# A change to a kernel

A Trainium2 kernel in raw Bass. Each change is traced through the code before it is run; then its result is given, and at the end why.

## The inputs

From the reference program:

~~~python
D_MODEL = 2048
BATCH = 1
SEQ = 512
DEPTH = 1
CHUNK = 64
N_MEM = 256
RMS_EPS = 1e-5
NEG_INF = -1e30
A_HEAD_DIM = 64
A_WIDTH = D_MODEL // 4
A_HEADS = A_WIDTH // A_HEAD_DIM
A_PREV_CHUNKS = 8
A_MAX_REL = 128
B_HEAD_DIM = 64
B_WIDTH = D_MODEL // 2
B_HEADS = B_WIDTH // B_HEAD_DIM
B_LORA_W = 64
B_LORA_A = 64
B_LORA_V = 32
B_LORA_G = 160
B_GN_EPS = 64e-5
C_HEAD_DIM = 64
C_WIDTH = D_MODEL // 4
C_HEADS = C_WIDTH // C_HEAD_DIM
C_KV_HEADS = 2
C_KV_WIDTH = C_KV_HEADS * C_HEAD_DIM
C_WINDOW = 128
C_PREV_CHUNKS = C_WINDOW // CHUNK - 1
T5_BUCKETS = 32
T5_MAX_DIST = 128
MIX_WIDTH = A_WIDTH + B_WIDTH + C_WIDTH
X_HEADS = 4
X_HEAD_DIM = 128
X_WIDTH = X_HEADS * X_HEAD_DIM
D_FF = 4 * D_MODEL
B_SHIFT_SIZES = (B_WIDTH, B_WIDTH, B_WIDTH, B_LORA_W, B_LORA_A, B_LORA_G)
B_SHIFT_WIDTH = sum(B_SHIFT_SIZES)
B_SHIFT_SPLITS = [int(i) for i in np.cumsum(B_SHIFT_SIZES)[:-1]]
B_OFF = 3 * A_WIDTH
C_OFF = B_OFF + B_SHIFT_WIDTH
~~~

The reference program's inputs, by name, type and shape:

~~~text
x: float32 [1, 512, 2048]
mem: float32 [1, 256, 2048]
norm_mix: float32 [1, 2048]
w_in: float32 [1, 2048, 5664]
w_vres_down: float32 [0, 2048, 32]
w_out: float32 [1, 2048, 2048]
a_rel_bias: float32 [1, 257, 8]
rwkv_mu: float32 [1, 3360]
rwkv_mu_vres: float32 [0, 32]
rwkv_w0: float32 [1, 1024]
rwkv_w_up: float32 [1, 64, 1024]
rwkv_a0: float32 [1, 1024]
rwkv_a_up: float32 [1, 64, 1024]
rwkv_v0: float32 [0, 1024]
rwkv_v_up: float32 [0, 32, 1024]
rwkv_g_up: float32 [1, 160, 1024]
rwkv_k_k: float32 [1, 1024]
rwkv_k_a: float32 [1, 1024]
rwkv_r_k: float32 [1, 16, 64]
rwkv_ln_w: float32 [1, 1024]
rwkv_ln_b: float32 [1, 1024]
c_sinks: float32 [1, 8]
t5_bias: float32 [32, 8]
norm_x: float32 [1, 2048]
norm_mem: float32 [1, 2048]
x_wq: float32 [1, 2048, 512]
x_wk: float32 [1, 2048, 512]
x_wv: float32 [1, 2048, 512]
x_wo: float32 [1, 512, 2048]
norm_mlp: float32 [1, 2048]
mlp_w1: float32 [1, 2048, 8192]
mlp_w2: float32 [1, 8192, 2048]
norm_final: float32 [2048]
~~~

## The kernel

This version passes the check below. Parts that the changes do not touch are left out, as marked.

~~~python
from contextlib import ExitStack
import numpy as np
import concourse.bass as bass
from concourse import mybir
F32 = mybir.dt.float32
F32R = mybir.dt.float32r
ALU = mybir.AluOpType
ACT = mybir.ActivationFunctionType
P = 128
SEQ, D, N_MEM, D_FF = 512, 2048, 256, 8192
TT = SEQ // P
KT = D // P
L = 64
NC = SEQ // L
PAIRS = 8
# ... lines 16 to 39 left out
MU_R, MU_K, MU_V, W0, A0, K_K, K_A, R_K, N_PRM = range(9)
HALF_W0, HALF_A0, ONE_MINUS_KA = range(3)
LEVELS = [2, 4, 8, 16, 32]
def hybrid_layer(nc, x, x_turned, mem_turned, gains, w_lora, w_pairs, w_rest, pair_prm, fin_prm, gup_tail, lora_mu,
                 a_line, c_line, sinks, norm_final, out):
    top = ExitStack()
    with top:
        def alloc(stack):
            return lambda name, shape, dt=F32: stack.enter_context(nc.sbuf_tensor(name, shape, dt))
        def sem(name):
            return top.enter_context(nc.semaphore(name))
# ... lines 51 to 63 left out
        ps = top.enter_context(nc.psum_tensor("ps", [P, 8, 512], F32))
        scr_y = nc.dram_tensor("scr_y", (PAIRS, P, SEQ), F32).ap()
# ... lines 66 to 68 left out
        x_t = s1("x_t", [P, KT, SEQ])
        x_sq = s1("x_sq", [P, 4, SEQ])
        x_sum = s1("x_sum", [P, SEQ])
# ... lines 72 to 98 stand in the diff
        bonus_v = s2("bonus_v", [P, 3, SEQ])
        bonv = [bonus_v[:, i, :] for i in range(3)]
        m128 = bonus_v[:, :, :].rearrange("p a b -> p (a b)")[:, 0:10 * P].rearrange("p (i n) -> p i n", n=P)
# ... lines 102 to 130 left out
        lay3.close()
        s = {n: sem(n) for n in """
            rq_ready sq_ready sum_ready row_mm row_mean row_root row_ready in_done memt_in gain_in line_in prm_in fprm_in lmu_in consts ones_set zeroed pool_step
# ... lines 134 to 143 stand in the diff
            relu_done mid_hi_done mid_done out_ready out_stored
            """.split()}
        xt_in = [sem(f"xt_in{u}") for u in range(UNITS)]
        w_landed = [sem(f"w_landed{i}") for i in range(RAW)]
        def part(c):
            return slice(c * L, (c + 1) * L)
        HALF = (slice(0, L), slice(L, P))
        def chunks(buf):
            return buf[:, :].rearrange("p (c t) -> p c t", c=NC)
        def bank(b):
# ... lines 154 to 161 stand in the diff
            return 2 * {"lora": LORA_W, "pair": PAIR_W, "rest": REST_W}[kind]
        def in_slot(buf, n):
            first = n % SPL_IN * 2 * PAIR_W
            return buf[:, first:first + width_of("lora" if n < UNITS else "pair")]
# ... lines 166 to 237 left out
        def _(pool):
            steps = [0]
            def step(ins):
                steps[0] += 1
                ins.then_inc(s["pool_step"], 1)
                pool.wait_ge(s["pool_step"], steps[0])
# ... lines 244 to 249 left out
            pool.dma_start(prm[:, :], pair_prm[0]).then_inc(s["prm_in"], 16)
            pool.dma_start(fprm[:, :], fin_prm[0]).then_inc(s["fprm_in"], 16)
            pool.dma_start(gup2[96:P, :], gup_tail[0]).then_inc(s["fprm_in"], 16)
# ... lines 253 to 271 left out
            for i, b in enumerate(LEVELS):
                level(m128[:, 5 + i, :], b, False)
            for dst, src in ((mk_up, 0), (mk_upi, 1), (mk_lo, 2), (mk_1, 3), (mk_1T, 4)):
                for hf in HALF:
                    step(nc.gpsimd.tensor_copy(dst[hf, :], m128[hf, src, hf]))
            for i in range(len(LEVELS)):
                for hf in HALF:
# ... lines 279 to 284 stand in the diff
                step(nc.gpsimd.memset(ones2[hf, hf], 1.0))
                step(nc.gpsimd.memset(mean2[hf, hf], 1.0 / L))
            step(nc.gpsimd.memset(rm[:, :], 1.0))
            step(nc.gpsimd.memset(chunks(rm)[:, :, 0:1], 0.0))
            for i in range(3):
                step(nc.gpsimd.memset(pad[i][:, 0:1], 0.0))
            step(nc.gpsimd.memset(g_pad[:, :, 0:1], 1.0))
            pool.sem_inc(s["consts"], 1)
            for g in range(G_C, G_IN):
                (q, elem), _, (f, fin) = stages(g)
                if elem and q < PAIRS - 1:
                    pool.wait_ge(s["bon_ev"], q + 1)
# ... lines 297 to 302 stand in the diff
                    step(nc.gpsimd.tensor_tensor(yc[:, :], yc[:, :], bonv[f % 3][:, :], ALU.add))
                    pool.wait_ge(s["gate_ev"], f + 1)
                    nc.gpsimd.tensor_tensor(yc[:, :], yc[:, :], gs[:, :], ALU.mult).then_inc(s["y_fin"], 1)
                    pool.wait_ge(s["y_fin"], f + 1)
                    pool.dma_start(scr_y[f], yc[:, :]).then_inc(s["y_stored"], 16)
                    if f < PAIRS - 1:
                        pool.dma_start(fprm[:, :], fin_prm[f + 1]).then_inc(s["fprm_in"], 16)
                        pool.dma_start(gup2[96:P, :], gup_tail[f + 1]).then_inc(s["fprm_in"], 16)
                if g == G_IN - 1:
                    pool.wait_ge(s["y_stored"], 16 * PAIRS)
# ... lines 313 to 322 left out
            pool.dma_start(sink[:, :], sinks.to_broadcast([P, 8])).then_inc(s["sink_in"], 16)
            for t in range(8):
# ... lines 325 to 329 left out
                for half in range(2):
# ... lines 331 to 337 left out
                    if n == 5:
                        pool.wait_ge(s["y_lo"], PAIRS)
# ... lines 340 to 357 left out
        def _(act):
            def copy(dst, src, scale=1.0):
                return nc.scalar.activation(dst, src, ACT.Copy, scale=scale)
# ... lines 361 to 391 left out
            def squared(j, kt, dst, src):
                if kt >= 4:
                    act.wait_ge(s["sum_ready"], KT * j + kt - 3)
                nc.scalar.activation(dst[:, kt % 4, :], src[:, kt, :], ACT.Square).then_inc(s["sq_ready"], 1)
# ... lines 396 to 398 left out
            def turned_hi(k, nb, gidx, tile):
                for kt in range(4 * nb, 4 * nb + 4):
                    act.wait_ge(s["tr_mm"], KT * (k - 2) + kt + 1)
                    copy(tile(kt), bank(turn_bank(k, kt)), scale=gain[:, gidx, kt:kt + 1]).then_inc(s["norm_hi"], 1)
# ... lines 403 to 413 left out
            def position(p, g):
                (q, elem), _, (f, fin) = stages(g)
                par = q % 2
# ... lines 417 to 421 left out
                if g == G_IN - 1 and p == 23:
                    row_root(1, mem_row, 3, N_MEM)
# ... lines 424 to 433 stand in the diff
                    nc.scalar.activation(pad[0][:, 1:1 + SEQ], kk_[:, :], ACT.Square,
                                         scale=col(prm, K_K)).then_inc(s["sq_k"], 1)
# ... lines 436 to 453 stand in the diff
                if p == 7 and fin:
                    act.wait_ge(s["var_eps"], f + 1)
# ... lines 456 to 472 stand in the diff
                        x_hi(n)
                    if n < UNITS * G_IN:
# ... lines 475 to 480 left out
                    if g == 1 and u == 0:
                        act.wait_ge(s["lora_shift"], 1)
                        nc.scalar.activation(lora[0:L, 0, :], lora[0:L, 0, :], ACT.Tanh).then_inc(s["lora_act"], 1)
# ... lines 484 to 494 stand in the diff
            def att_step(st):
                n = st - 2
                if 0 <= n < N_UNITS_ATT:
# ... lines 498 to 501 left out
                    copy(att_pT[:, n % 2, 0:keys], ps[:, 6, 0:keys]).then_inc(s["pT_ev"], 1)
                n = st - 3
                if n >= 0 and n % 8 == 7:
                    t = n // 8
                    act.wait_ge(s["o_mm"], n + 1)
                    copy(act_hi[:, t if t < 4 else t + 8, :], bank(7)).then_inc(s["o_hi"], 1)
# ... lines 508 to 519 left out
            for g in range(G_XK, G_XQ):
                for u in range(UNITS):
                    v = UNITS * (g - G_XK) + u
                    hi_next(g, u)
                    if v < TT:
                        act.wait_ge(s["vt_mm"], v + 1)
                        copy(vt[:, v, :], ps[:, 6:8, :].rearrange("p a b -> p (a b)")[:, 0:640]).then_inc(s["vt_ev"], 1)
                    if 4 <= v < 4 + PAIRS:
                        act.wait_ge(s["y_landed"], 16 * PAIRS)
                        copy(act_hi[:, v, :], y_in[:, v - 4, :]).then_inc(s["y_hi"], 1)
# ... lines 530 to 549 left out
            for st in range(16 + 3):
                n = st
                if n < 16:
# ... lines 553 to 555 left out
                    nc.scalar.activation(x_p[:, n % 4, :], x_s[:, n % 2, :], ACT.Exp, bias=x_c[:, n % 4, 1:2],
                                         scale=rq[:, 0, n % 4:n % 4 + 1],
# ... lines 558 to 608 left out
        def _(dve):
# ... lines 610 to 624 left out
            def inverse_rms(k, tiles, parts):
# ... lines 626 to 631 left out
                dve.drain()
            def summed(j, kt, total, sq):
# ... lines 634 to 636 left out
                else:
                    dve.wait_ge(s["sum_ready"], KT * j + kt)
                    V.tensor_tensor(total, total, sq[:, kt % 4, :], ALU.add).then_inc(s["sum_ready"], 1)
            def row_mean(j, row, b, n):
                dve.wait_ge(s["row_mm"], j + 1)
                V.tensor_scalar(row, ps[:, b, 0:n], 1.0 / D, RMS_EPS, ALU.mult, ALU.add).then_inc(s["row_mean"], 1)
# ... lines 643 to 645 left out
            def gained_lo(k, kt, gidx, dst_hi, dst_lo, src):
                dve.wait_ge(s["norm_hi"], KT * k + kt + 1)
                V.scalar_tensor_tensor(dst_lo[:, kt, :], src[:, kt, :], gain[:, gidx, kt:kt + 1],
                                       dst_hi[:, kt, :].bitcast(F32), ALU.mult, ALU.subtract).then_inc(s["norm_lo"], 1)
# ... lines 650 to 653 left out
            def turned_lo(k, nb, gidx, tile_hi, tile_lo):
                for kt in range(4 * nb, 4 * nb + 4):
                    dve.wait_ge(s["norm_hi"], KT * k + kt + 1)
                    V.scalar_tensor_tensor(tile_lo(kt), bank(turn_bank(k, kt)), gain[:, gidx, kt:kt + 1],
                                           tile_hi(kt).bitcast(F32), ALU.mult, ALU.subtract).then_inc(s["norm_lo"], 1)
# ... lines 659 to 664 left out
            for n in range(1, SPL_IN - 1):
                x_lo(n)
# ... lines 667 to 672 stand in the diff
            mem_hi = mid_hi[:, :, :].rearrange("p a (b n) -> p (a b) n", n=N_MEM)
            mem_lo = mid_lo[:, :, :].rearrange("p a (b n) -> p (a b) n", n=N_MEM)
            def position(p, g):
                (q, elem), _, (f, fin) = stages(g)
                par = q % 2
                LV = len(LEVELS)
# ... lines 679 to 687 left out
                if p == 0 and elem:
                    dve.wait_ge(s["prm_in"], 16 * (q + 1))
                    V.tensor_scalar(prm2[:, 0:2], prm[:, W0:W0 + 2], 0.5, None, ALU.mult)
                    V.tensor_scalar(prm2[:, 2:3], ka_col, -1.0, 1.0, ALU.mult, ALU.add).then_inc(s["small_prm"], 1)
                    dve.wait_ge(s["in_evac"], 3 * (q + G_PAIR + 1))
                    for dst, src in zip((rr, kk_, vv), pad):
                        V.tensor_tensor(dst[:, :], src[:, 0:SEQ], src[:, 1:1 + SEQ], ALU.subtract)
                if p == 1 and elem:
                    dve.drain()
                    for i, (dst, src) in enumerate(zip((rr, kk_, vv), pad)):
# ... lines 698 to 708 stand in the diff
                    dve.wait_ge(s["za_ev"], q + 1)
                    V.tensor_scalar(aa[:, :], aa[:, :], 0.5, 0.5, ALU.mult, ALU.add)
                if p == 3 and elem:
                    dve.drain()
                    V.tensor_tensor_scan(cs[:, :], rm[:, :], sg[:, :], 0.0, ALU.mult, ALU.add).then_inc(s["cum_ready"], 1)
# ... lines 714 to 720 stand in the diff
                if p == 5 and elem:
                    dve.drain()
                    V.tensor_tensor(kp[:, :], kp[:, :], kk_[:, :], ALU.mult)
                if p == 6 and elem:
                    dve.drain()
# ... lines 726 to 732 stand in the diff
                    dve.wait_ge(s["ss_sqrt"], q + 1)
                    V.reciprocal(T2[:, 0:SEQ // 2], T2[:, 0:SEQ // 2])
                if p == 8 and elem:
                    V.reciprocal(T2[:, SEQ // 2:], T2[:, SEQ // 2:])
                    dve.drain()
                    V.scalar_tensor_tensor(kkn[:, :], kk_[:, :], kk_col, T2, ALU.mult, ALU.mult)
                if p == 8 and elem:
                    dve.drain()
                    V.scalar_tensor_tensor(chunks(aT[par]), chunks(kkn), -1.0, g_pad[:, :, 0:L],
                                           ALU.mult, ALU.mult).then_inc(s["ab_ready"], 1)
                if p == 9 and elem:
# ... lines 744 to 769 stand in the diff
                                    ALU.add).then_inc(s["inv_init"], 1)
                if p == 13 and fin:
                    dve.wait_ge(s["var_sqrt"], f + 1)
                    V.reciprocal(ysq[:, :], ysq[:, :]).then_inc(s["rstd_ready"], 1)
# ... lines 774 to 790 stand in the diff
                else:
                    dve.wait_ge(s["w_used"], UNITS * (g + 1))
                if m == 0:
                    if g == 0:
                        dve.wait_ge(s["row_ready"], 1)
                    elif g == 1:
# ... lines 797 to 799 left out
                    else:
                        dve.wait_ge(s["bon_ev"], g - G_PAIR)
# ... lines 802 to 805 left out
            for g in range(G_IN):
                _, (c, chain), _ = stages(g)
                for u in range(UNITS):
# ... lines 809 to 819 left out
                    if g == 1 and u == 0:
# ... lines 821 to 825 left out
                        dve.drain()
# ... lines 827 to 830 left out
                    if g == 1 and u == 1:
                        dve.wait_ge(s["lora_act"], 2)
                        V.tensor_scalar(lora[:, 1:3, :], lora[:, 1:3, :], 0.5, 0.5, ALU.mult,
                                        ALU.add).then_inc(s["lora_act"], 1)
                    if chain and u:
# ... lines 836 to 850 stand in the diff
            lo(UNITS * G_IN, 0, rest_slot(w_lo, 0), rest_slot(w_hi, 0))
            def att_step(st):
                n = st - 1
                if 0 <= n < N_UNITS_ATT:
                    kind, keys = unit_of(n)[0], unit_of(n)[5]
                    dve.wait_ge(s["p_exp"], n + 1)
                    if kind == "C":
                        V.tensor_tensor(att_c[:, n % 4, 2:3], att_c[:, n % 4, 2:3], att_c[:, n % 4, 3:4], ALU.add)
                        dve.drain()
                    V.reciprocal(att_c[:, n % 4, 0:1], att_c[:, n % 4, 2:3])
                    dve.drain()
# ... lines 862 to 864 left out
                if n < N_UNITS_ATT:
                    kind, t, half, i, key0, keys = unit_of(n)
                    hd = n // 4
                    dve.wait_ge(s["sc_mm"], n + 1)
                    dve.wait_ge(s["bias_ready"], hd + 1)
# ... lines 870 to 941 left out
            for st in range(16 + 3):
                n = st
                if n < 16:
# ... lines 945 to 947 left out
                    V.tensor_tensor_reduce(out=x_s[:, n % 2, :], in0=ps[:, n % 2, 0:N_MEM], in1=x_zero[:, :],
                                           scale=1.0, scalar=-3e38, op0=ALU.add, op1=ALU.max,
# ... lines 950 to 1001 left out
            dve.drain()
# ... lines 1003 to 1008 left out
        def _(pe):
            mm = nc.tensor.matmul
# ... lines 1011 to 1014 left out
            def row_of_sums(j, total, n):
                pe.wait_ge(s["ones_set"], 1)
                pe.wait_ge(s["sum_ready"], KT * (j + 1))
                mm(ps[:, 3, 0:n], ones[:, :], total, start=True, stop=True).then_inc(s["row_mm"], 1)
# ... lines 1019 to 1024 left out
            def both(dst, lhsT, rhs, start, stop):
                for hf in HALF:
                    last = mm(dst[hf], lhsT[hf], rhs[hf], start=start, stop=stop)
                return last
            def grams(b, lhsT, rhs):
# ... lines 1030 to 1038 stand in the diff
            def position(p, g):
                (q, elem), _, (f, fin) = stages(g)
                par = q % 2
                if g == 0 and p == 18:
                    row_of_sums(0, x_sum[:, :], SEQ)
                if g == G_IN - 1 and p == 21:
                    pe.wait_ge(s["var_eps"], PAIRS)
                    row_of_sums(1, mem_sum, N_MEM)
                if p == 0 and elem:
                    pe.wait_ge(s["prm_in"], 16 * (q + 1))
                    pe.wait_ge(s["lora_act"], 3)
# ... lines 1050 to 1133 stand in the diff
            def chain_u(c, u):
                par = c % 2
# ... lines 1136 to 1160 stand in the diff
                for u in range(UNITS):
                    pe.wait_ge(s["w_split"], UNITS * g + u + 1)
# ... lines 1163 to 1197 left out
            def att_step(st):
                n = st
                if n < N_UNITS_ATT:
# ... lines 1201 to 1207 left out
                    hf = HALF[half]
# ... lines 1209 to 1359 left out
def kernel(x, mem, norm_mix, w_in, w_vres_down, w_out, a_rel_bias, rwkv_mu, rwkv_mu_vres, rwkv_w0, rwkv_w_up, rwkv_a0,
# ... lines 1361 to 1374 left out
    pair_of = [np.concatenate([wi[:, b_off + j * b_w + p * P:b_off + j * b_w + (p + 1) * P] for j in range(3)], axis=1)
# ... lines 1376 to 1394 left out
    prm = np.stack([v.reshape(PAIRS, P) for v in vecs], axis=2)
    wa_up = np.concatenate([arr(rwkv_w_up)[0], arr(rwkv_a_up)[0]], axis=0).reshape(P, PAIRS, P).transpose(1, 0, 2)
    g_up = arr(rwkv_g_up)[0].reshape(160, PAIRS, P).transpose(1, 0, 2)
    fin = np.stack([arr(rwkv_ln_w)[0].reshape(PAIRS, P), arr(rwkv_ln_b)[0].reshape(PAIRS, P)], axis=2)
# ... lines 1399 to 1421 left out
~~~

## The check

Each version is built for the chip and then run in the instruction-level simulator with its race detector on. The run must end, and the outputs must be finite and agree with the reference within bounds. A version can fail by a data race, a semaphore race, a deadlock, NaN or inf, wrong values, a read of memory that it has not written, or a refusal by the build. The simulator fills memory that was never written with NaN and refuses most reads of bytes that still belong to an earlier tile.

## Change 1, to the kernel above

~~~diff
--- before.py
+++ after.py
@@ -72,27 +72,29 @@
         lay1.close()
         s2 = alloc(lay2)
         rr, kk_, vv = s2("r_s", [P, SEQ]), s2("k_s", [P, SEQ]), s2("v_s", [P, SEQ])
-        sg, aa, cs = s2("sig_w", [P, SEQ]), s2("a_gate", [P, SEQ]), s2("cum_sig", [P, SEQ])
+        sg, cs = s2("sig_w", [P, SEQ]), s2("cum_sig", [P, SEQ])
+        keys_b = s2("keys_b", [P, NC, 2, L])
         g_inv = s2("g_inv", [P, SEQ])
-        kkn, kp, kk_dec = s2("kk_norm", [P, SEQ]), s2("k_mod", [P, SEQ]), s2("k_dec", [P, SEQ])
-        m_ab, m_abT = s2("m_ab", [P, SEQ]), s2("m_abT", [P, SEQ])
-        inv, t_lev = s2("inv", [P, SEQ]), s2("t_level", [P, SEQ])
-        yb, yc, ysq, gs = s2("y_raw", [P, SEQ]), s2("y_cent", [P, SEQ]), s2("y_sq", [P, SEQ]), s2("gate", [P, SEQ])
+        kkn, kp = s2("kk_norm", [P, SEQ]), s2("k_mod", [P, SEQ])
+        m_ab = s2("m_ab", [P, SEQ])
+        aa, inv, t_lev = m_ab, cs, sg
+        ysq, gs = s2("y_sq", [P, SEQ]), s2("gate", [P, SEQ])
         two = lambda name: [s2(f"{name}{i}", [P, SEQ]) for i in range(2)]
-        rT, aT, b_tok, k_tok, v_tok = two("r_dec"), two("a_dec"), two("b_tok"), two("k_tok"), two("v_tok")
-        makT, mrbT = two("makT"), two("mrbT")
+        rT, aT, invT, yy = two("r_dec"), two("a_dec"), two("invT"), two("y_cent")
+        pair_of = lambda name: [s2(f"{name}{i}", [P, 2, SEQ]) for i in range(2)]
+        m_a, m_r = pair_of("gram_a"), pair_of("gram_r")
         rms_row, ones = s2("rms_row", [P, SEQ]), s2("ones", [P, P])
-        mrkT, invT = two("mrkT"), two("invT")
+        tok, uv = pair_of("tok_bk"), pair_of("uv")
         g_pad = s2("g_pad", [P, NC, L + 1])
         g_last = s2("g_last", [P, 2, NC])
-        z_s, u_s = s2("z_s", [P, L]), s2("u_s", [P, L])
+        z_s = s2("z_s", [P, L])
         st_s, st_g = s2("state", [P, 2, L]), s2("state_decayed", [P, L])
         prm, prm2 = s2("prm", [P, N_PRM + P]), s2("prm2", [P, 3])
         fprm, gup2 = s2("fprm", [P, 2 + P]), s2("gup2", [P, P])
         lora = s2("lora", [P, 3, SEQ])
         lmu = s2("lora_mu", [P, 3])
         rm = s2("restart", [P, SEQ])
-        eye2, ones2, mean2 = s2("eye2", [P, L]), s2("ones2", [P, P]), s2("mean2", [P, P])
+        eye2, cen2, ones2, mean2 = s2("eye2", [P, L]), s2("center2", [P, L]), s2("ones2", [P, P]), s2("mean2", [P, P])
         mk_up, mk_upi, mk_lo, mk_1, mk_1T = (s2(n, [P, L]) for n in ("mk_up", "mk_upi", "mk_lo", "mk_1", "mk_1T"))
         mk_lev = s2("mk_lev", [P, len(LEVELS), L])
         pad = [s2(f"pad{i}", [P, 1 + SEQ]) for i in range(3)]
@@ -134,10 +136,10 @@
             ssq_act ssq_dve ms_ready rms_sqrt tr_mm norm_hi norm_lo
             w_hi_done w_split w_used in_evac lora_shift lora_act
             small_prm shifted zw_mm za_mm zw_ev za_ev sq_k ss_mm ss_max ss_sqrt cum_ready g_ready e_ready bon_in bon_mm bon_ev
-            vtok_mm vtok_ev ktok_mm ktok_ev btok_mm btok_ev ab_ready kt_ready bt_ready
-            mak_mm mak_ev mrk_mm mrk_ev mrb_mm mrb_ev mab_mm mabT_mm mab_ev mabT_ev inv_init
+            vtok_mm vtok_ev tok_mm tok_ev ab_ready kt_ready bt_ready
+            gram_a_mm gram_a_ev gram_r_mm gram_r_ev mab_mm mab_ev inv_init
             t_mm t_ev x_mm x_ev xT_mm xT_ev
-            z_mm z_ev u_mm u_ev s_mm s_ev y_mm y_ev mean_mm yc_ready ysq_ready var_mm var_eps var_sqrt rstd_ready gate_mm gate_ev y_fin y_stored
+            z_mm z_ev u_mm u_ev sy_mm y_ev ysq_ready var_mm var_eps var_sqrt rstd_ready gate_mm gate_ev y_fin y_stored
             qkv_stored v_in y_landed y_hi y_lo vt_mm vt_ev qk_in bias_in bias_ready sink_in
             sc_mm sc_max sc_neg p_exp p_ready pT_mm pT_ev o_mm o_hi o_lo
             h_in gout_in bank_evac xs_mm xs_max xs_neg xp_exp xp_ready xpT_mm xpT_ev xo_mm xo_hi xo_lo xvt_mm xvt_ev
@@ -154,8 +156,16 @@
             return ps[:, b, :]
         def falling(v):
             return v[:, ::-1]
-        def over_chunks(m):
-            return m.rearrange("p (o t) -> p o t", o=1).to_broadcast([P, NC, L])
+        def over_chunks(m, n=NC):
+            return m.rearrange("p (o t) -> p o t", o=1).to_broadcast([m.shape[0], n, L])
+        B_TOK, B_W, B_A, B_CHAIN = 3, 5, 6, 7
+        def b_part(hd):
+            return keys_b[HALF[hd], :, hd, :]
+        def k_part(hd):
+            return keys_b[HALF[hd], :, 1 - hd, :]
+        def stack_of(hd):
+            own, other = HALF[hd], HALF[1 - hd]
+            return own, other
         def col(buf, i):
             return buf[:, i:i + 1]
         def width_of(kind):
@@ -279,6 +289,7 @@
                     step(nc.gpsimd.tensor_copy(mk_lev[hf, i, :], m128[hf, 5 + i, hf]))
             for hf in HALF:
                 step(nc.gpsimd.tensor_copy(eye2[hf, :], ident[hf, hf]))
+            step(nc.gpsimd.tensor_scalar(cen2[:, :], eye2[:, :], 1.0, -1.0 / L, ALU.mult, ALU.add))
             step(nc.gpsimd.memset(ones2[:, :], 0.0))
             step(nc.gpsimd.memset(mean2[:, :], 0.0))
             for hf in HALF:
@@ -297,6 +308,7 @@
                     pool.dma_start(prm[:, :], pair_prm[q + 1]).then_inc(s["prm_in"], 16)
                 if fin:
                     pool.wait_ge(s["rstd_ready"], f + 1)
+                    yc = yy[f % 2]
                     step(nc.gpsimd.tensor_tensor(yc[:, :], yc[:, :], ysq[:, :], ALU.mult))
                     pool.wait_ge(s["fprm_in"], 32 * (f + 1))
                     step(nc.gpsimd.tensor_scalar(yc[:, :], yc[:, :], col(fprm, 0), col(fprm, 1), ALU.mult, ALU.add))
@@ -424,10 +436,10 @@
                 if p == 0 and elem:
                     act.wait_ge(s["small_prm"], q + 1)
                     act.wait_ge(s["zw_mm"], q + 1)
-                    nc.scalar.activation(sg[:, :], bank(4), ACT.Tanh, scale=0.5,
+                    nc.scalar.activation(sg[:, :], bank(B_W), ACT.Tanh, scale=0.5,
                                          bias=col(prm2, HALF_W0)).then_inc(s["zw_ev"], 1)
                     act.wait_ge(s["za_mm"], q + 1)
-                    nc.scalar.activation(aa[:, :], bank(5), ACT.Tanh, scale=0.5,
+                    nc.scalar.activation(aa[:, :], bank(B_A), ACT.Tanh, scale=0.5,
                                          bias=col(prm2, HALF_A0)).then_inc(s["za_ev"], 1)
                 if p == 2 and elem:
                     act.wait_ge(s["shifted"], q + 1)
@@ -436,18 +448,21 @@
                 if p == 3 and fin:
                     if f:
                         act.wait_ge(s["y_fin"], f)
-                    act.wait_ge(s["yc_ready"], f + 1)
-                    nc.scalar.activation(ysq[:, :], yc[:, :], ACT.Square).then_inc(s["ysq_ready"], 1)
+                    act.wait_ge(s["y_ev"], NC * (f + 1))
+                    nc.scalar.activation(ysq[:, :], yy[f % 2][:, :], ACT.Square).then_inc(s["ysq_ready"], 1)
                 if p == 3 and elem:
                     act.wait_ge(s["vtok_mm"], q + 1)
-                    copy(v_tok[par][:, :], bank(3)).then_inc(s["vtok_ev"], 1)
+                    for hd in range(2):
+                        own, other = stack_of(hd)
+                        last = copy(uv[par][other, hd, :], ps[other, B_TOK, :])
+                    last.then_inc(s["vtok_ev"], 1)
                 if p == 4 and elem:
                     act.wait_ge(s["cum_ready"], q + 1)
                     nc.scalar.activation(g_pad[:, :, 1:1 + L], chunks(cs), ACT.Exp, scale=-LOGW).then_inc(s["g_ready"], 1)
                     nc.scalar.activation(g_inv[:, :], cs[:, :], ACT.Exp, scale=LOGW).then_inc(s["g_ready"], 1)
                 if p == 5 and fin:
                     act.wait_ge(s["gate_mm"], f + 1)
-                    copy(gs[:, :], bank(5)).then_inc(s["gate_ev"], 1)
+                    copy(gs[:, :], bank(B_A)).then_inc(s["gate_ev"], 1)
                 if p == 6 and elem:
                     act.wait_ge(s["ss_max"], q + 1)
                     nc.scalar.activation(pad[1][:, 1:1 + SEQ], pad[1][:, 1:1 + SEQ], ACT.Sqrt).then_inc(s["ss_sqrt"], 1)
@@ -456,17 +471,12 @@
                     nc.scalar.activation(ysq[:, :], ysq[:, :], ACT.Sqrt).then_inc(s["var_sqrt"], 1)
                 if p == 7 and elem:
                     load_tables(ACT.Exp)
-                if p == 9 and elem:
-                    act.wait_ge(s["ktok_mm"], q + 1)
-                    copy(k_tok[par][:, :], bank(3)).then_inc(s["ktok_ev"], 1)
                 if p == 13 and elem:
-                    act.wait_ge(s["btok_mm"], q + 1)
-                    copy(b_tok[par][:, :], bank(3)).then_inc(s["btok_ev"], 1)
+                    act.wait_ge(s["tok_mm"], q + 1)
+                    copy(tok[par][:, :, :].rearrange("p h n -> p (h n)"),
+                         ps[:, B_TOK:B_TOK + 2, :].rearrange("p b n -> p (b n)")).then_inc(s["tok_ev"], 1)
             for g in range(G_IN):
                 _, (c, chain), (f, fin) = stages(g)
-                if fin:
-                    act.wait_ge(s["y_mm"], f + 1)
-                    copy(yb[:, :], bank(7)).then_inc(s["y_ev"], 1)
                 for u in range(UNITS):
                     n = UNITS * g + u + SPL_IN - 1
                     if n < UNITS:
@@ -484,11 +494,13 @@
                         nc.scalar.activation(lora[:, 1:3, :], lora[:, 1:3, :], ACT.Tanh, scale=0.5).then_inc(s["lora_act"], 1)
                     if chain:
                         act.wait_ge(s["z_mm"], NC * c + u + 1)
-                        copy(z_s[:, :], ps[:, 6, 0:L]).then_inc(s["z_ev"], 1)
+                        copy(z_s[:, :], ps[:, B_CHAIN, 0:L]).then_inc(s["z_ev"], 1)
                     position(3 * u, g)
                     if chain:
                         act.wait_ge(s["u_mm"], NC * c + u + 1)
-                        copy(u_s[:, :], ps[:, 6, L:2 * L]).then_inc(s["u_ev"], 1)
+                        for hd, hf in enumerate(HALF):
+                            last = copy(uv[c % 2][hf, hd, part(u)], ps[hf, B_CHAIN, L:2 * L])
+                        last.then_inc(s["u_ev"], 1)
                     position(3 * u + 1, g)
                     position(3 * u + 2, g)
             hi(0, UNITS * G_IN // RAW + 1, rest_slot(w_hi, 0), UNITS * G_IN)
@@ -667,6 +679,10 @@
                 lo_in(n)
             T1, T2 = pad[0][:, 1:1 + SEQ], pad[1][:, 1:1 + SEQ]
             ka_col, rk_col, kk_col = col(prm, K_A), col(prm, R_K), col(prm, K_K)
+            def masked_pair(dst, b, m):
+                return V.tensor_tensor(dst[:, :, :].rearrange("p h (c t) -> p (h c) t", t=L),
+                                       ps[:, b:b + 2, :].rearrange("p h (c t) -> p (h c) t", t=L),
+                                       over_chunks(m, 2 * NC), ALU.mult)
             def masked(dst, b, m):
                 return V.tensor_tensor(chunks(dst), ps[:, b, :].rearrange("p (c t) -> p c t", c=NC),
                                        over_chunks(m), ALU.mult)
@@ -698,11 +714,6 @@
                         last = V.scalar_tensor_tensor(dst[:, :], dst[:, :], col(prm, MU_R + i), src[:, 1:1 + SEQ],
                                                       ALU.mult, ALU.add)
                     last.then_inc(s["shifted"], 1)
-                if p == 2 and fin:
-                    dve.wait_ge(s["mean_mm"], f + 1)
-                    if f:
-                        dve.wait_ge(s["y_stored"], 16 * f)
-                    V.tensor_tensor(yc[:, :], yb[:, :], bank(3), ALU.subtract).then_inc(s["yc_ready"], 1)
                 if p == 2 and elem:
                     dve.wait_ge(s["zw_ev"], q + 1)
                     V.tensor_scalar(sg[:, :], sg[:, :], 0.5, 0.5, ALU.mult, ALU.add)
@@ -714,7 +725,7 @@
                     V.tensor_scalar(kp[:, :], aa[:, :], ka_col, prm2[:, 2:3], ALU.mult, ALU.add)
                 if p == 5 and elem:
                     dve.wait_ge(s["ss_mm"], q + 1)
-                    V.tensor_scalar(T2, bank(4), 1e-24, None, ALU.max).then_inc(s["ss_max"], 1)
+                    V.tensor_scalar(T2, bank(B_W), 1e-24, None, ALU.max).then_inc(s["ss_max"], 1)
                 if p == 5 and fin:
                     dve.wait_ge(s["var_mm"], f + 1)
                     V.tensor_scalar(ysq[:, :], bank(3), GN_EPS, None, ALU.add).then_inc(s["var_eps"], 1)
@@ -726,7 +737,9 @@
                     V.scalar_tensor_tensor(T1, rr[:, :], rk_col, kp[:, :], ALU.mult, ALU.mult).then_inc(s["bon_in"], 1)
                 if p == 6 and elem:
                     dve.wait_ge(s["g_ready"], 2 * (q + 1))
-                    V.tensor_tensor(kk_dec[:, :], kp[:, :], g_inv[:, :], ALU.mult).then_inc(s["kt_ready"], 1)
+                    for hd, hf in enumerate(HALF):
+                        last = V.tensor_tensor(k_part(hd), chunks(kp)[hf], chunks(g_inv)[hf], ALU.mult)
+                    last.then_inc(s["kt_ready"], 1)
                     V.tensor_tensor(chunks(rT[par]), chunks(rr), g_pad[:, :, 1:1 + L], ALU.mult)
                     V.tensor_copy(g_last[:, par, :], g_pad[:, :, L:L + 1].rearrange("p c o -> p (c o)"))
                 if p == 7 and elem:
@@ -744,26 +757,26 @@
                     V.tensor_tensor(aa[:, :], aa[:, :], kkn[:, :], ALU.mult)
                 if p == 10 and elem:
                     dve.drain()
-                    V.tensor_tensor(aa[:, :], aa[:, :], g_inv[:, :], ALU.mult).then_inc(s["bt_ready"], 1)
+                    for hd, hf in enumerate(HALF):
+                        last = V.tensor_tensor(b_part(hd), chunks(aa)[hf], chunks(g_inv)[hf], ALU.mult)
+                    last.then_inc(s["bt_ready"], 1)
                 if p == 10 and elem:
                     dve.wait_ge(s["bon_mm"], q + 1)
                     if q >= 3:
                         dve.wait_ge(s["y_fin"], q - 2)
-                    V.tensor_tensor(bonv[q % 3][:, :], bank(5), vv[:, :], ALU.mult).then_inc(s["bon_ev"], 1)
+                    V.tensor_tensor(bonv[q % 3][:, :], bank(B_A), vv[:, :], ALU.mult).then_inc(s["bon_ev"], 1)
                 if p == 11 and elem:
-                    dve.wait_ge(s["mak_mm"], q + 1)
-                    masked(makT[par], 4, mk_up[:, :]).then_inc(s["mak_ev"], 1)
-                    dve.wait_ge(s["mrk_mm"], q + 1)
-                    masked(mrkT[par], 5, mk_upi[:, :]).then_inc(s["mrk_ev"], 1)
+                    dve.wait_ge(s["gram_a_mm"], q + 1)
+                    masked_pair(m_a[par], B_W, mk_up[:, :]).then_inc(s["gram_a_ev"], 1)
                 if p == 12 and elem:
                     dve.wait_ge(s["mab_mm"], q + 1)
-                    masked(m_ab, 4, mk_lo[:, :]).then_inc(s["mab_ev"], 1)
-                    dve.wait_ge(s["mabT_mm"], q + 1)
-                    masked(m_abT, 5, mk_up[:, :]).then_inc(s["mabT_ev"], 1)
+                    masked(m_ab, B_TOK, mk_lo[:, :]).then_inc(s["mab_ev"], 1)
                 if p == 13 and elem:
                     dve.drain()
                     V.tensor_tensor(chunks(inv), chunks(m_ab), over_chunks(mk_1[:, :]), ALU.mult)
-                    V.tensor_tensor(chunks(invT[par]), chunks(m_abT), over_chunks(mk_1T[:, :]), ALU.mult)
+                    for hd, hf in enumerate(HALF):
+                        V.tensor_tensor(chunks(invT[par])[hf], m_a[par][hf, hd, :].rearrange("p (c t) -> p c t", t=L),
+                                        over_chunks(mk_1T[hf, :]), ALU.mult)
                     dve.drain()
                     V.tensor_tensor(chunks(inv), chunks(inv), over_chunks(eye2[:, :]), ALU.add)
                     V.tensor_tensor(chunks(invT[par]), chunks(invT[par]), over_chunks(eye2[:, :]),
@@ -774,17 +787,17 @@
                 if p >= 14 and p % 2 == 0 and elem:
                     lv = (p - 14) // 2
                     dve.wait_ge(s["t_mm"], LV * q + lv + 1)
-                    masked(t_lev, 4, mk_lev[:, lv, :]).then_inc(s["t_ev"], 1)
+                    masked(t_lev, B_W, mk_lev[:, lv, :]).then_inc(s["t_ev"], 1)
                     if lv == 0:
-                        dve.wait_ge(s["mrb_mm"], q + 1)
-                        masked(mrbT[par], 3, mk_upi[:, :]).then_inc(s["mrb_ev"], 1)
+                        dve.wait_ge(s["gram_r_mm"], q + 1)
+                        masked_pair(m_r[par], B_TOK, mk_upi[:, :]).then_inc(s["gram_r_ev"], 1)
                 if p >= 15 and p % 2 == 1 and elem:
                     lv = (p - 15) // 2
                     if lv < LV - 1:
                         dve.wait_ge(s["x_mm"], (LV - 1) * q + lv + 1)
-                        V.tensor_tensor(inv[:, :], inv[:, :], bank(5), ALU.add).then_inc(s["x_ev"], 1)
+                        V.tensor_tensor(inv[:, :], inv[:, :], bank(B_A), ALU.add).then_inc(s["x_ev"], 1)
                     dve.wait_ge(s["xT_mm"], LV * q + lv + 1)
-                    V.tensor_tensor(invT[par][:, :], invT[par][:, :], bank(3), ALU.add).then_inc(s["xT_ev"], 1)
+                    V.tensor_tensor(invT[par][:, :], invT[par][:, :], bank(B_TOK), ALU.add).then_inc(s["xT_ev"], 1)
             def evacuate(g, m):
                 if m < 2:
                     dve.wait_ge(s["in_done"], 2 * g + m + 1)
@@ -836,15 +849,19 @@
                         dve.drain()
                         V.tensor_scalar(st_g[:, :], st_s[:, u % 2, :], g_last[:, c % 2, u:u + 1], None, ALU.mult)
                     for third in range(3):
-                        if chain and third == 2 and u < NC - 1:
-                            dve.wait_ge(s["s_mm"], (NC - 1) * c + u + 1)
-                            dst, gl = st_s[:, (u + 1) % 2, :], g_last[:, c % 2, u:u + 1]
-                            if u == 0:
-                                V.tensor_scalar(dst, ps[:, 6, 2 * L:3 * L], gl, None, ALU.mult).then_inc(s["s_ev"], 1)
-                            else:
-                                dve.drain()
-                                V.scalar_tensor_tensor(dst, ps[:, 6, 2 * L:3 * L], gl, st_g[:, :],
-                                                       ALU.mult, ALU.add).then_inc(s["s_ev"], 1)
+                        if chain and third == 2:
+                            dve.wait_ge(s["sy_mm"], NC * c + u + 1)
+                            if u < NC - 1:
+                                dst, gl = st_s[:, (u + 1) % 2, :], g_last[:, c % 2, u:u + 1]
+                                if u == 0:
+                                    V.tensor_scalar(dst, ps[:, B_CHAIN, 2 * L:3 * L], gl, None, ALU.mult)
+                                else:
+                                    dve.drain()
+                                    V.scalar_tensor_tensor(dst, ps[:, B_CHAIN, 2 * L:3 * L], gl, st_g[:, :],
+                                                           ALU.mult, ALU.add)
+                            if u == 0 and c >= 2:
+                                dve.wait_ge(s["y_stored"], 16 * (c - 1))
+                            V.tensor_copy(yy[c % 2][:, part(u)], ps[:, B_CHAIN, 3 * L:4 * L]).then_inc(s["y_ev"], 1)
                         position(3 * u + third, g)
                         if u == UNITS - 1:
                             evacuate(g, third)
@@ -1030,9 +1047,17 @@
                 for c in range(NC):
                     last = both(ps[:, b, part(c)], lhsT[:, part(c)], rhs[:, part(c)], True, True)
                 return last
-            def to_tokens(b, src):
+            def stacked(b, rhs):
                 for c in range(NC):
-                    last = both(ps[:, b, part(c)], src[:, part(c)], eye2, True, True)
+                    for hd, hf in enumerate(HALF):
+                        lhsT = keys_b[hf, c, :, :].rearrange("p i t -> p (i t)")
+                        last = mm(ps[:, b + hd, part(c)], lhsT, rhs(hf, c), start=True, stop=True)
+                return last
+            def values(b):
+                for c in range(NC):
+                    for hd in range(2):
+                        own, other = stack_of(hd)
+                        last = mm(ps[other, b, part(c)], vv[own, part(c)], cen2[own, :], start=True, stop=True)
                 return last
             T1 = pad[0][:, 1:1 + SEQ]
             LV = len(LEVELS)
@@ -1050,84 +1075,85 @@
                     if q:
                         pe.wait_ge(s["t_ev"], LV * q)
                         pe.wait_ge(s["x_ev"], (LV - 1) * q)
-                    mm(bank(4), prm[0:L, N_PRM:], lora[0:L, 0, :], start=True, stop=True).then_inc(s["zw_mm"], 1)
-                    mm(bank(5), prm[L:P, N_PRM:], lora[L:P, 0, :], start=True, stop=True).then_inc(s["za_mm"], 1)
-                if p == 1 and fin:
-                    pe.wait_ge(s["y_ev"], f + 1)
-                    pe.wait_ge(s["xT_ev"], LV * min(q, PAIRS))
-                    mm(bank(3), mean2[:, :], yb[:, :], start=True, stop=True).then_inc(s["mean_mm"], 1)
+                    mm(bank(B_W), prm[0:L, N_PRM:], lora[0:L, 0, :], start=True, stop=True).then_inc(s["zw_mm"], 1)
+                    mm(bank(B_A), prm[L:P, N_PRM:], lora[L:P, 0, :], start=True, stop=True).then_inc(s["za_mm"], 1)
                 if p == 3 and elem:
                     pe.wait_ge(s["shifted"], q + 1)
-                    if fin:
-                        pe.wait_ge(s["yc_ready"], f + 1)
-                    elif q:
+                    if q:
                         pe.wait_ge(s["xT_ev"], LV * q)
-                    to_tokens(3, vv).then_inc(s["vtok_mm"], 1)
+                    values(B_TOK).then_inc(s["vtok_mm"], 1)
                 if p == 4 and elem:
                     pe.wait_ge(s["sq_k"], q + 1)
                     pe.wait_ge(s["zw_ev"], q + 1)
-                    mm(bank(4), ones2[:, :], T1, start=True, stop=True).then_inc(s["ss_mm"], 1)
+                    mm(bank(B_W), ones2[:, :], T1, start=True, stop=True).then_inc(s["ss_mm"], 1)
                 if p == 5 and fin:
                     pe.wait_ge(s["ysq_ready"], f + 1)
                     if elem:
                         pe.wait_ge(s["vtok_ev"], q + 1)
                         pe.wait_ge(s["za_ev"], q + 1)
-                    mm(bank(3), mean2[:, :], ysq[:, :], start=True, stop=True).then_inc(s["var_mm"], 1)
+                    else:
+                        pe.wait_ge(s["xT_ev"], LV * PAIRS)
+                    mm(bank(B_TOK), mean2[:, :], ysq[:, :], start=True, stop=True).then_inc(s["var_mm"], 1)
                     pe.wait_ge(s["fprm_in"], 32 * (f + 1))
-                    mm(bank(5), fprm[:, 2:2 + P], lora[:, 1, :], start=True, stop=False)
-                    mm(bank(5), gup2[96:P, :], lora[96:P, 2, :], start=False, stop=True).then_inc(s["gate_mm"], 1)
+                    mm(bank(B_A), fprm[:, 2:2 + P], lora[:, 1, :], start=True, stop=False)
+                    mm(bank(B_A), gup2[96:P, :], lora[96:P, 2, :], start=False, stop=True).then_inc(s["gate_mm"], 1)
                 if p == 8 and elem:
                     pe.wait_ge(s["bon_in"], q + 1)
                     if fin:
                         pe.wait_ge(s["gate_ev"], f + 1)
                     pe.wait_ge(s["za_ev"], q + 1)
-                    mm(bank(5), ones2[:, :], T1, start=True, stop=True).then_inc(s["bon_mm"], 1)
-                if p == 9 and elem:
+                    mm(bank(B_A), ones2[:, :], T1, start=True, stop=True).then_inc(s["bon_mm"], 1)
+                if p == 11 and elem:
                     pe.wait_ge(s["kt_ready"], q + 1)
+                    pe.wait_ge(s["ab_ready"], q + 1)
+                    pe.wait_ge(s["bt_ready"], q + 1)
+                    pe.wait_ge(s["ss_max"], q + 1)
+                    pe.wait_ge(s["bon_ev"], q + 1)
+                    stacked(B_W, lambda hf, c: aT[par][hf, part(c)]).then_inc(s["gram_a_mm"], 1)
+                if p == 12 and elem:
                     pe.wait_ge(s["vtok_ev"], q + 1)
                     if fin:
                         pe.wait_ge(s["var_eps"], f + 1)
-                    to_tokens(3, kk_dec).then_inc(s["ktok_mm"], 1)
-                if p == 10 and elem:
-                    pe.wait_ge(s["ab_ready"], q + 1)
-                    pe.wait_ge(s["ss_max"], q + 1)
-                    grams(4, kk_dec, aT[par]).then_inc(s["mak_mm"], 1)
-                if p == 11 and elem:
-                    pe.wait_ge(s["bon_ev"], q + 1)
-                    grams(5, kk_dec, rT[par]).then_inc(s["mrk_mm"], 1)
-                if p == 12 and elem:
-                    pe.wait_ge(s["bt_ready"], q + 1)
-                    pe.wait_ge(s["mak_ev"], q + 1)
-                    grams(4, aT[par], aa).then_inc(s["mab_mm"], 1)
-                    pe.wait_ge(s["mrk_ev"], q + 1)
-                    grams(5, aa, aT[par]).then_inc(s["mabT_mm"], 1)
+                    for c in range(NC):
+                        for hd, hf in enumerate(HALF):
+                            last = mm(ps[hf, B_TOK, part(c)], aT[par][hf, part(c)], b_part(hd)[:, c, :],
+                                      start=True, stop=True)
+                    last.then_inc(s["mab_mm"], 1)
                 if p == 13 and elem:
-                    pe.wait_ge(s["ktok_ev"], q + 1)
-                    to_tokens(3, aa).then_inc(s["btok_mm"], 1)
+                    pe.wait_ge(s["mab_ev"], q + 1)
+                    stacked(B_TOK, lambda hf, c: eye2[hf, :]).then_inc(s["tok_mm"], 1)
                 if p >= 14 and p % 2 == 0 and elem:
                     lv = (p - 14) // 2
                     if lv == 0:
-                        pe.wait_ge(s["btok_ev"], q + 1)
-                        grams(3, aa, rT[par]).then_inc(s["mrb_mm"], 1)
+                        pe.wait_ge(s["tok_ev"], q + 1)
+                        stacked(B_TOK, lambda hf, c: rT[par][hf, part(c)]).then_inc(s["gram_r_mm"], 1)
+                        pe.wait_ge(s["gram_a_ev"], q + 1)
                         pe.wait_ge(s["inv_init"], q + 1)
                     else:
                         pe.wait_ge(s["x_ev"], (LV - 1) * q + lv)
-                    grams(4, m_abT, inv).then_inc(s["t_mm"], 1)
+                    for c in range(NC):
+                        for hd, hf in enumerate(HALF):
+                            last = mm(ps[hf, B_W, part(c)], m_a[par][hf, hd, part(c)], inv[hf, part(c)],
+                                      start=True, stop=True)
+                    last.then_inc(s["t_mm"], 1)
                 if p >= 15 and p % 2 == 1 and elem:
                     lv = (p - 15) // 2
                     pe.wait_ge(s["t_ev"], LV * q + lv + 1)
                     if lv:
                         pe.wait_ge(s["xT_ev"], LV * q + lv)
                     if lv < LV - 1:
-                        grams(5, invT[par], t_lev).then_inc(s["x_mm"], 1)
-                    pe.wait_ge(s["mrb_ev"], q + 1)
-                    grams(3, t_lev, invT[par]).then_inc(s["xT_mm"], 1)
+                        grams(B_A, invT[par], t_lev).then_inc(s["x_mm"], 1)
+                    pe.wait_ge(s["gram_r_ev"], q + 1)
+                    grams(B_TOK, t_lev, invT[par]).then_inc(s["xT_mm"], 1)
             def chain_z(c, u):
                 par = c % 2
-                dst = ps[:, 6, 0:L]
-                if u:
-                    pe.wait_ge(s["s_ev"], (NC - 1) * c + u)
-                last = both(dst, makT[par][:, part(u)], v_tok[par][:, part(u)], True, u == 0)
+                if NC * c + u:
+                    pe.wait_ge(s["y_ev"], NC * c + u)
+                dst = ps[:, B_CHAIN, 0:L]
+                for hd in range(2):
+                    own, other = stack_of(hd)
+                    last = mm(dst[own], m_a[par][other, hd, part(u)], uv[par][other, hd, part(u)],
+                              start=True, stop=u == 0)
                 if u:
                     last = both(dst, aT[par][:, part(u)], st_s[:, u % 2, :], False, True)
                 last.then_inc(s["z_mm"], 1)
@@ -1136,25 +1162,23 @@
                 if u == 0:
                     pe.wait_ge(s["xT_ev"], LV * (c + 1))
                 pe.wait_ge(s["z_ev"], NC * c + u + 1)
-                both(ps[:, 6, L:2 * L], invT[par][:, part(u)], z_s, True, True).then_inc(s["u_mm"], 1)
+                both(ps[:, B_CHAIN, L:2 * L], invT[par][:, part(u)], z_s, True, True).then_inc(s["u_mm"], 1)
             def chain_sy(c, u):
                 par = c % 2
                 pe.wait_ge(s["u_ev"], NC * c + u + 1)
-                if u < NC - 1:
-                    both(ps[:, 6, 2 * L:3 * L], b_tok[par][:, part(u)], u_s, True, False)
-                    both(ps[:, 6, 2 * L:3 * L], k_tok[par][:, part(u)], v_tok[par][:, part(u)], False, True).then_inc(s["s_mm"], 1)
-                if u == 0 and c:
-                    pe.wait_ge(s["y_ev"], c)
-                dst = ps[:, 7, part(u)]
-                both(dst, u_s, mrbT[par][:, part(u)], True, False)
-                last = both(dst, v_tok[par][:, part(u)], mrkT[par][:, part(u)], False, u == 0)
+                dst = ps[:, B_CHAIN, 3 * L:4 * L]
+                for hd, hf in enumerate(HALF):
+                    last = mm(dst[hf], uv[par][:, hd, part(u)], m_r[par][:, hd, part(u)], start=True, stop=u == 0)
                 if u:
                     last = both(dst, st_s[:, u % 2, :], rT[par][:, part(u)], False, True)
-                if u == NC - 1:
-                    last.then_inc(s["y_mm"], 1)
+                if u < NC - 1:
+                    for hd, hf in enumerate(HALF):
+                        last = mm(ps[hf, B_CHAIN, 2 * L:3 * L], tok[par][:, hd, part(u)], uv[par][:, hd, part(u)],
+                                  start=True, stop=True)
+                last.then_inc(s["sy_mm"], 1)
             pe.wait_ge(s["ones_set"], 1)
             for i in range(12):
-                mm(ps[:, 7, 0:P], ones[:, :], ones[:, :], start=True, stop=True)
+                mm(ps[:, B_CHAIN, 0:P], ones[:, :], ones[:, :], start=True, stop=True)
             for g in range(G_IN):
                 _, (c, chain), _ = stages(g)
                 cols = (0, P, 160) if g == 0 else (0, P, 2 * P)
~~~

### Trace

1. The diff in order.
- Buffers: `aa, inv, t_lev = m_ab, cs, sg`. New are `keys_b` [P,8,2,64], `yy`, `m_a`, `m_r`, `tok`, `uv` and `cen2`. Gone are `kk_dec`, `m_abT`, `yb`, `u_s` and the token and gram pairs.
- Semaphores: new `tok_*`, `gram_a_*`, `gram_r_*`, `sy_mm`. Gone are `s_mm`, `s_ev`, `y_mm`, `mean_mm`, `yc_ready` and others.
- Banks: `B_TOK, B_W, B_A, B_CHAIN = 3, 5, 6, 7`. Pairs 3-4 and 5-6 are written by `stacked`.
- Pool: builds `cen2`; `yc = yy[f % 2]`.
- ACT: `sg`/`aa` from banks 5/6, `ysq` from `yy`, v into `uv`, one `tok` copy at p 13, u into `uv`.
- DVE: no centring subtraction; `masked_pair`; keys written by halves; per-chunk y copy.
- PE: `stacked`, `values`, shorter chain.

2. Space. In 2 KiB units the replaced group held 33 and now holds 34 (sg, cs 2; keys_b 2; g_inv 1; kkn, kp 2; m_ab 1; ysq, gs 2; four `two` names 8; m_a, m_r 8; tok, uv 8). `u_s` frees the 256 bytes that `cen2` takes. Growth is 2 KiB and the total cannot be formed. `ones` and `rms_row` now follow 3+2+2+1+2+1+2+8+8 = 29 units, 58 KiB into the layer. The printed tiles of the first layer (`x_t` 32 KiB, `x_sq` 8, `x_sum` 2) make 42 KiB, so on printed lines no overlap appears.

3. Stack layout. For hd 0, `b_part` is index 0 and `k_part` index 1; for hd 1 the reverse. `stacked` uses a [64,128] lhsT, so index 0 lands on partitions 0-63. Hence the own half always holds b and the other half k, for both heads. `m_a[hf, hd]` is therefore b against a under `mk_up`, the old `m_abT`, and `m_a[other, hd]` is the old `makT`. Both old r grams took `mk_upi`, as `m_r` does. `tok[:, hd]` carries b own, k other; `uv` carries u own, v other. The K=128 products in `chain_sy` pair matching rows.

4. Does centring v lose anything? `values` multiplies by `cen2` = eye − 1/64 on the value dimension. u, the state and y are linear in v along that dimension, so y leaves the chain already centred. The bonus reads `vv`, which stays raw. `cen2` is stepped before `pool.sem_inc(s["consts"], 1)`, beside `eye2`. The old mean subtraction is replaced exactly.

5. Alias `aa`/`m_ab`. ACT writes at p 0, DVE last reads `aa` at p 10 when writing `b_part`, and `m_ab` is written at p 12 on DVE. PE reads `keys_b`, not `aa`. The next ACT write waits for `za_mm`, which PE issues after `pe.wait_ge(s["t_ev"], LV * q)`; the p 13 read precedes those increments.

6. Alias `inv`/`cs`. ACT reads `cs` at p 4; DVE waited `g_ready` 2(q+1) at p 6 before p 13 writes `inv`. PE reads `inv` last at p 22; DVE waits `t_mm` 5q+5 there, before the next p 3 scan. Alias `t_lev`/`sg`: PE reads `t_lev` last at p 23, and the next `sg` write waits `zw_mm`. The Trainium skill's TensorE page states that matmuls complete in program order, so that increment covers the read.

7. Can `keys_b` be overwritten while PE reads it? The last read is `gram_r` at p 14. DVE waits `gram_r_mm` q+1 there, ahead of the next p 6. Closed.

8. Banks 5-6. The `gram_a` write at p 11 waits `ss_max` for bank 5 and `bon_ev` for bank 6; p 8 waited `gate_ev`. `t_mm` waits `gram_a_ev`, which also covers `x_mm` in bank 6. The next p 0 waits `t_ev` and `x_ev`.

9. Banks 3-4. `values` waits `xT_ev` 5q, var waits `vtok_ev`, `mab` waits `var_eps`, `tok` waits `mab_ev`, `gram_r` waits `tok_ev`, `xT` waits `gram_r_ev`. In groups with fin but no elem, the new `else` waits `xT_ev` 40. That also follows the last `x_ev`, so the gate write to bank 6 is covered.

10. Bank 7, c=0. At u=0 `NC * c + u` is 0, so no wait. z, `z_ev` 1, u, `u_ev` 1, sy, `sy_mm` 1; DVE reads state, then y, `y_ev` 1. At u=1 z waits `y_ev` 1. At u=7 no state product; `last` is the y product, `sy_mm` 8, `y_ev` 8. c=1, u=0 waits 8; c=7, u=7 waits 63. The state write precedes the y copy on DVE, a strict FIFO, so dropping `s_ev` leaves `st_s` ordered. The same `sy_mm` wait releases the other `st_s` slot for overwriting.

11. Accumulation bits. In `chain_sy` the two starting products write separate halves, and the Trainium skill's PSUM page makes clearing per bank and quadrant. So hd 1 does not clear hd 0's bits before `both(..., False, True)` adds. The state start comes after y is complete. z has the same form.

12. Different row tiles in z: hd 0 reads rows 64-127 and writes partitions 0-63, then the `aT` product reads rows 0-63 into the same place. The PSUM page warns of concurrent writes from different row tiles. Between them stands hd 1's product on rows 0-63, so `aT`'s half 0 follows it on that row group. Half 1 likewise follows the row-64 use only at one matmul's remove. No semaphore stands between; PE queue order is all there is. This stays a residual risk rather than a shown failure.

13. `yy` reuse. At c=2, u=0 DVE waits `y_stored` 16: f=0, stored during the previous group. The next store needs `rstd_ready` from a later p 13, so a second store cannot fill the count. At c=7 it waits 96. ACT waits `y_ev` 8(f+1) before squaring.

14. Deadlock. DVE waits `sy_mm` before position 3u+2. PE's positions 5, 8, 11, 14, 17, 20 and 23 need only earlier DVE positions (for 11, p 10; for 14, p 13; for 23, p 22). ACT p 13 needs `tok_mm`, which needs DVE p 12. PE's exact interleaving of the chain is left out, but neither order forms a cycle here.

15. `uv` and `tok` reuse at q+2: ACT's write waits `vtok_mm` or `tok_mm`, issued by PE after that slot's chain. All 128 rows are written before the K=128 reads: `vtok_ev` is waited at p 12, `tok_ev` at p 14, `u_ev` in the chain. New DVE operands start in matching halves, and each stacked row tile has its own bank.

16. Weighing. No certain fault was found. The riskiest access is the z product in bank 7, with its crossed row tiles and its reuse of one bank for z, u, state and y. The line that closes the reuse is `pe.wait_ge(s["y_ev"], NC * c + u)`. The crossed row tiles, 2 KiB of growth and unprinted bank users remain. The forecast is that the version passes.

Verdict before the run: it passes the check (chance of passing: 77 in 100).

### Result

The version failed with a data race.

~~~text
PsumBankConflict: PSUM bank conflict (core 0): PE WRITE(ps) and the earlier PE WRITE(ps) both use PSUM bank 7, partitions 0-31, and nothing orders them: the earlier instruction is PE instruction #1070 and engine PE is only synchronized with PE instructions through #1063. PSUM collision: two Tensor Engine matmuls from different row tiles (stationary operands at SBUF partitions 64 and 0, tiling mode 64x64) write the same PSUM bank quadrant (partitions 0-63 and 0-63) without ordering. The PE array runs different row tiles of one tiling mode concurrently; on trn2 this is NRT error 1004 (PSUM_COLLISION) at 4 or more fp32 columns per matmul and silently wrong sums at 1-2 columns.
Prior Instruction I-7665 :  PE Matmult wait:S[y_ev]>=1 out=[dt.float32@ps_set+3584:[[4096, 64], [1, 64]]] in=[dt.float32@uv0_set+65600:[[1024, 64], [1, 64]], dt.float32@gram_a0_set+65600:[[1024, 64], [1, 64]]] start_tensor_calc=True stop_tensor_calc=False tile_size=(64, 64) tile_position=(64, 0) 
Current Instruction I-7667 :  PE Matmult out=[dt.float32@ps_set+3584:[[4096, 64], [1, 64]]] in=[dt.float32@state_set+64:[[128, 64], [1, 64]], dt.float32@a_dec0_set+64:[[512, 64], [1, 64]]] start_tensor_calc=False stop_tensor_calc=True tile_size=(64, 64) tile_position=(0, 0) 
~~~

## Trying a fix

Step 12 found this: in `chain_z` at u=1, I-7665 reads `uv0` on rows 64-127, I-7667 reads `state` on rows 0-63, and both write bank 7, partitions 0-63. Queue order does not separate them. The PE must wait for the crossed products' completion; half 1 needs it too.

~~~diff
--- before.py
+++ after.py
@@ -139,5 +139,5 @@
             vtok_mm vtok_ev tok_mm tok_ev ab_ready kt_ready bt_ready
             gram_a_mm gram_a_ev gram_r_mm gram_r_ev mab_mm mab_ev inv_init
-            t_mm t_ev x_mm x_ev xT_mm xT_ev
+            t_mm t_ev x_mm x_ev xT_mm xT_ev z_kv
             z_mm z_ev u_mm u_ev sy_mm y_ev ysq_ready var_mm var_eps var_sqrt rstd_ready gate_mm gate_ev y_fin y_stored
             qkv_stored v_in y_landed y_hi y_lo vt_mm vt_ev qk_in bias_in bias_ready sink_in
@@ -1156,4 +1156,6 @@
                               start=True, stop=u == 0)
                 if u:
+                    last.then_inc(s["z_kv"], 1)
+                    pe.wait_ge(s["z_kv"], (NC - 1) * c + u)
                     last = both(dst, aT[par][:, part(u)], st_s[:, u % 2, :], False, True)
                 last.then_inc(s["z_mm"], 1)
~~~

The second crossed product raises `z_kv` once per chunk with u > 0, seven times per pair, so the wait for `(NC - 1) * c + u` covers both products before either `aT` product starts. It waits on issued PE work only, so no cycle forms. One semaphore is added where the change removed several. What remains is `chain_sy`, which mixes 128-row and 64-row products in bank 7; the gate products already mix row counts in one bank. A pass is likely. Chance of passing: 82 in 100.

The patched version read memory that it had not written, or went out of bounds.

~~~text
RuntimeError: Attempt to read data for sbuf tensor ones (id: 46) accessed memory that's potentially conflicting with
  - mid_lo (line 48, 
~~~

### A second try, on top of the first

The first fault is gone: the run no longer reports bank 7, and a fault it hid shows. The message, cut after `mid_lo (line 48, `, says a read of `ones` meets bytes of `mid_lo`. In units of 2 KiB, the unchanged kernel puts 32 before `rms_row`, so it starts at 64 KiB and `ones` at 66 KiB. The change puts 29 there, because `tok, uv` follow them: `ones` falls to 60 KiB. `row_of_sums(1, mem_sum, N_MEM)` reads `ones` in the last group, where likely `mid_lo`, overlaid on this layer, is already in use below 64 KiB. A repair can give `rms_row` and `ones` their old offsets. The same shift took `yy[1]` and `ysq` off the old places of `yc` and `ysq`, so those are restored as well.

~~~diff
--- before.py
+++ after.py
@@ -77,13 +77,14 @@
         g_inv = s2("g_inv", [P, SEQ])
         kkn, kp = s2("kk_norm", [P, SEQ]), s2("k_mod", [P, SEQ])
+        two = lambda name: [s2(f"{name}{i}", [P, SEQ]) for i in range(2)]
+        rT, aT, yy = two("r_dec"), two("a_dec"), two("y_cent")
+        ysq, gs = s2("y_sq", [P, SEQ]), s2("gate", [P, SEQ])
+        invT = two("invT")
+        pair_of = lambda name: [s2(f"{name}{i}", [P, 2, SEQ]) for i in range(2)]
+        m_a, m_r, tok = pair_of("gram_a"), pair_of("gram_r"), pair_of("tok_bk")
+        rms_row, ones = s2("rms_row", [P, SEQ]), s2("ones", [P, P])
+        uv = pair_of("uv")
         m_ab = s2("m_ab", [P, SEQ])
         aa, inv, t_lev = m_ab, cs, sg
-        ysq, gs = s2("y_sq", [P, SEQ]), s2("gate", [P, SEQ])
-        two = lambda name: [s2(f"{name}{i}", [P, SEQ]) for i in range(2)]
-        rT, aT, invT, yy = two("r_dec"), two("a_dec"), two("invT"), two("y_cent")
-        pair_of = lambda name: [s2(f"{name}{i}", [P, 2, SEQ]) for i in range(2)]
-        m_a, m_r = pair_of("gram_a"), pair_of("gram_r")
-        rms_row, ones = s2("rms_row", [P, SEQ]), s2("ones", [P, P])
-        tok, uv = pair_of("tok_bk"), pair_of("uv")
         g_pad = s2("g_pad", [P, NC, L + 1])
         g_last = s2("g_last", [P, 2, NC])
~~~

Units before `yy` are 3+2+2+1+2+4 = 14, so `yy[1]` takes the old place of `yc` and `ysq`, `gs` their own; 2+12 more bring `rms_row` to 32 and `ones` to 33. After them stand 5 units where 4 stood, so the total stays that of the failing version, which was built and ran. The chain's buffers below 64 KiB rest on unprinted waits that must already guard their predecessors. Such a wait, now on a recounted semaphore, is the main risk. Chance of passing: 77 in 100.

The patched version passed the check.

The passing run bears out both repairs: the `z_kv` wait orders the crossed products before the `aT` products, and the new places clear the `ones` conflict. No chip ran it. The change's stacking is kept. Which access to `mid_lo` met `ones` was a guess at left-out lines, and restoring `yy[1]` and `ysq` was not tested alone.

## Why change 1 failed

The deciding rule is printed in the first message and in the Trainium skill's PSUM page: different row tiles of one tiling mode may not write one bank and quadrant unordered. That page measured error 1004 at 4 or more fp32 columns per matmul, and these have 64, so a chip is at risk too. The wait on `y_ev` precedes both terms and orders neither against the other. The older `chain_z` used `both` for both terms, so each output half always came from its own row tile.

The second fault falls under the check's rule on memory: overlaid layers may share bytes, but not while a tile of one is still to be read and a tile of the other is in use there. `ones` had stood behind 32 units and `rms_row`; the change moved it down by 6 KiB without touching `row_of_sums`, which reads `ones`. Where `mid_lo` lies and when it is in use stand on left-out lines.

The trace in hindsight. Step 12 found the exact pair, then weakened it: "hd 1's product on rows 0-63, so `aT`'s half 0 follows it on that row group." By the operands, hd 1's product writes partitions 64-127 and `aT` half 0 writes 0-63, different column tiles, so nothing shown makes one hold the other back. Following hd 1's product in the queue is not waiting for its completion, which is what would cover hd 0's as well. For half 1 the step looked at the wrong product: the earlier use of rows 64-127 is hd 0's, which writes partitions 0-63, and two matmuls stand between it and half 1, not one. The product that half 1 can collide with is hd 1's, on rows 0-63 into partitions 64-127.

"PE queue order is all there is" was true, and that gap was the failure; calling it "a residual risk rather than a shown failure" was the misjudgement.

Step 16 then named `pe.wait_ge(s["y_ev"], NC * c + u)` as closing the reuse of bank 7. It does so from one chunk to the next, but it stands ahead of all the z products and cannot order them among themselves.

The counts of step 2 hold on recount, and it saw that `ones` had moved to follow 29 units. It compared the new place with the first layer's printed tiles alone. `mid_lo` and the layers opened on left-out lines were not weighed, and the move of a tile read as late as the last group was a risk to name.

To carry over. When a change moves a matmul's stationary operand to the other partition half, check every write into that output's PSUM bank and quadrant: two different row tiles of one tiling mode that write there need a completion wait between them, because TensorE queue order is not enough. When it also reorders allocations, recount the offset of each tile that outlives its neighbours against every overlaid layer, not the first one alone.
